# A change to a kernel

A Trainium2 kernel in Tile. Each change is traced through the code before it is run; then its result is given, and at the end why.

## The inputs

From the reference program:

~~~python
D_MODEL = 1024
BATCH = 1
SEQ = 1024
DEPTH = 1
CHUNK = 64
N_META = 16
Q_BLOCK = 128
N_PAD = Q_BLOCK - N_META
PREFIX = N_PAD + N_META
MIX_WIDTH = D_MODEL
RET_HEADS = 4
RET_DV = (MIX_WIDTH // 2) // RET_HEADS
RET_DK = RET_DV // 2
FOX_HEADS = 8
FOX_DH = (MIX_WIDTH // 2) // FOX_HEADS
D_FF = 2816
CONV_W = 3
ROPE_BASE = 10000.0
EPS = 1e-6
NEG = -1e30
RET_QK = RET_HEADS * RET_DK
RET_V = RET_HEADS * RET_DV
FOX_W = FOX_HEADS * FOX_DH
SPLIT_POINTS = (RET_QK, 2 * RET_QK, 2 * RET_QK + RET_V, 2 * RET_QK + 2 * RET_V,
                2 * RET_QK + 2 * RET_V + FOX_W, 2 * RET_QK + 2 * RET_V + 2 * FOX_W,
                2 * RET_QK + 2 * RET_V + 3 * FOX_W)
IN_WIDTH = 2 * RET_QK + 2 * RET_V + 3 * FOX_W + FOX_HEADS
kernel_name = "hymba_retention_fox_convffn_block"
_drawn_inputs = setup_inputs
def setup_inputs(seed: int = 0) -> dict:
    key = jax.random.key(seed)
    ks = jax.random.split(key, 13)
    f32 = jnp.float32
    return {
        "x": jax.random.normal(ks[0], (BATCH, SEQ, D_MODEL), f32),
        "meta_tokens": jax.random.normal(ks[1], (N_META, D_MODEL), f32),
        "attn_norm_g": 1.0 + 0.02 * jax.random.normal(ks[2], (DEPTH, D_MODEL), f32),
        "w_in": jax.random.normal(ks[3], (DEPTH, D_MODEL, IN_WIDTH), f32) * D_MODEL ** -0.5,
        "fox_forget_b": jax.random.uniform(ks[4], (DEPTH, FOX_HEADS), f32, 1.0, 5.0),
        "ret_norm_g": 1.0 + 0.02 * jax.random.normal(ks[5], (DEPTH, RET_V), f32),
        "w_out": jax.random.normal(ks[6], (DEPTH, MIX_WIDTH, D_MODEL), f32) * MIX_WIDTH ** -0.5,
        "ffn_norm_g": 1.0 + 0.02 * jax.random.normal(ks[7], (DEPTH, D_MODEL), f32),
        "w_up": jax.random.normal(ks[8], (DEPTH, D_MODEL, 2 * D_FF), f32) * D_MODEL ** -0.5,
        "conv_w": jax.random.normal(ks[9], (DEPTH, CONV_W, D_FF), f32) * CONV_W ** -0.5,
        "conv_b": 0.02 * jax.random.normal(ks[10], (DEPTH, D_FF), f32),
        "w_down": jax.random.normal(ks[11], (DEPTH, D_FF, D_MODEL), f32) * D_FF ** -0.5,
        "final_norm_g": 1.0 + 0.02 * jax.random.normal(ks[12], (D_MODEL,), f32),
    }
def setup_inputs(seed=0):
    import zlib
    import numpy as np
    out = dict(_drawn_inputs(seed))
    spreads = {}
    factors = {'attn_norm_g': 2.919,
     'ret_norm_g': 6.514,
     'ffn_norm_g': 4.136,
     'conv_b': 6.086,
     'final_norm_g': 2.891}
    for name, (base, spread) in spreads.items():
        noise = np.random.default_rng([zlib.crc32(name.encode()), seed]).standard_normal(out[name].shape)
        drawn = base * np.exp(spread * noise) if base else spread * noise
        out[name] = __import__('jax').numpy.asarray(drawn.astype(out[name].dtype))
    for name, factor in factors.items():
        out[name] = (out[name] * factor).astype(out[name].dtype)
    return out
~~~

## The kernel

This version passes the check below. Parts that the changes do not touch are left out, as marked.

~~~python
from contextlib import ExitStack, nullcontext
import numpy as np
import concourse.bass as bass
import concourse.tile as tile
from concourse import mybir
from concourse.bass import bass_isa
from concourse._compat import with_exitstack
F32 = mybir.dt.float32
F32R = mybir.dt.float32r
AF = mybir.ActivationFunctionType
ALU = mybir.AluOpType
PSUM = bass.MemoryType.PSUM
DRAM = bass.MemoryType.DRAM
P = 128
NM = 16
NF = 1024
NT = NM + NF
Q0 = 14
NQ = NT - Q0
KT = 8
NH_R = 4
NH_F = 8
NFT = 22
EPS = 1e-6
NEG = -1e30
CH_Q = [(0, 342), (342, 342), (684, 342)]
CX_T = [(0, 272), (272, 256), (528, 256), (784, 256)]
CX_Q = [(0, 258), (258, 256), (514, 256), (770, 256)]
TT = [(0, NM)] + [(NM + P * j, P) for j in range(8)]
KTILES = [(P * j, min(P, NT - P * j)) for j in range(9)]
S_AG, S_FG, S_LG, S_RG = 0, 8, 16, 24
S_CW, S_CB, S_FB, S_END = 28, 94, 116, 124
FX = {}
# ... lines 34 to 43 left out
CW = 272
XG = [0, NM + 256, NM+512, NM+768, NT]
# ... lines 46 to 50 left out
RV = 3
# ... lines 52 to 54 left out
NA = 6
NB_ = 0
RB = 2
# ... lines 58 to 68 left out
FCH = [(0, 512), (512, 256), (768, 256)]
SUME = [255, 0, 0]
OUTE = [127, 8, 66]
@with_exitstack
def tile_hymba_block(ctx, tc, xt, xn, wrv0, wrv1, wft, wout, wup, wdn, small, cst, rope, dtab, out):
    nc = tc.nc
    act, dve, pool, pe, sp = nc.scalar, nc.vector, nc.gpsimd, nc.tensor, nc.sync
    def f(t):
        return t.bitcast(F32)
    def mk(es, name, bufs=1, **kw):
        return es.enter_context(tc.tile_pool(name=name, bufs=bufs, reuse_waits="tile", **kw))
    cp = mk(ctx, "const")
    dr = ctx.enter_context(tc.tile_pool(name="dram", bufs=1, space=DRAM))
    eps_ = ExitStack()
    pj = mk(eps_, "psj", 3, space=PSUM)
    pq = mk(eps_, "psq", 3, space=PSUM)
    pv = mk(eps_, "psv", 2, space=PSUM)
    names = {id(pj): "psj", id(pq): "psq", id(pv): "psv"}
    mix_d = [dr.tile([P, NQ], F32, name=f"mix{k}") for k in range(KT)]
    def bank(pl):
        n = names[id(pl)]
        return pl.tile([P, 512], F32, tag=n, name=n)
    sm = cp.tile([P, S_END], F32, name="sm")
    idf = cp.tile([P, P], F32, name="idf")
    idr = cp.tile([P, P], F32R, name="idr")
    ones = cp.tile([P, 1], F32, name="ones")
    epsc = cp.tile([P, 1], F32, name="epsc")
# ... lines 96 to 100 left out
    def split(hi, lo, src, eng_lo):
        act.copy(hi, src)
        eng_lo.tensor_tensor(lo, src, f(hi), op=ALU.subtract)
    def rstd(d, n, src, scale, pl):
        pc, fc = (104, 10) if n == NT else (114, 9)
        ps = bank(pl)
        for c in range(fc):
            pe.matmul(ps[:pc, c:c + 1], lhsT=src[:, c::fc], rhs=ones, start=True, stop=True)
        r = cp.tile([P, 10], F32, tag="rst", name="rst", bufs=2)
        act.activation(r[:pc, :fc], ps[:pc, :fc], AF.Sqrt, bias=epsc[:pc], scale=scale)
        dve.reciprocal(r[:pc, :fc], r[:pc, :fc])
        sp.dma_start(d.rearrange("o (p c) -> (o p) c", c=fc), r[:pc, :fc])
    sp_ = mk(ctx, "st", 2)
    wa = ExitStack()
    xp = mk(wa, "xp")
    def xbuf(ci, name):
        return xp.tile([P, KT * 272 if ci == 0 else 2 * NQ], F32R, tag="x0" if ci == 0 else "xc", name=name,
                       bufs=2 if ci == 0 else 6)
    xc = [[xbuf(ci, f"x{e}{ci}")[:, :KT * (b - a)].rearrange("p (k n) -> p k n", k=KT) for e in "hl"]
          for ci, (a, b) in enumerate(zip(XG, XG[1:]))]
    def X(e, k, a, n):
        ci = max(i for i in range(4) if XG[i] <= a)
        return xc[ci][e][:, k, a - XG[ci]:a - XG[ci] + n]
    wb = ExitStack()
# ... lines 125 to 128 left out
    def stage(nm, dt=F32):
        return sp_.tile([P, NT], dt, tag="st", name=nm)
    def load_ft(name, eng_lo, after=None):
        off = FX[name]
        hs, ls = [], []
        for half in range(2):
            raw = wf.tile([P, 512], F32, tag="raw", name="f_raw", bufs=RB)
            with tc.issue_after(after.ins) if after is not None else nullcontext():
                sp.dma_start(raw, wft[:, off + half * 512:off + (half + 1) * 512])
            h = wg.tile([P, 4, P], F32R, tag="fh", name="f_hi")
# ... lines 139 to 144 left out
        hs, ls = unit
        pss = []
# ... lines 147 to 155 left out
        w_h, w_l = wt[k]
# ... lines 157 to 162 left out
        raw = pool_.tile([P, 520], F32, tag="raw", name="rv_raw", bufs=RV)
# ... lines 164 to 171 left out
        t1, t2, t3, t4 = [bb.tile([P, n], F32, tag=f"fg{i}", name=f"fg{i}") for i in range(4)]
        dve.scalar_tensor_tensor(t1, zf, -1.0, zf, op0=ALU.mult, op1=ALU.max)
        act.activation(t1, t1, AF.Exp, scale=-1.0)
        dve.tensor_scalar(t2, t1, 1.0, None, op0=ALU.add)
# ... lines 176 to 178 left out
        dve.tensor_tensor(t2, t2, t4, op=ALU.add)
# ... lines 180 to 182 left out
        dve.tensor_tensor(t1, t1, t2, op=ALU.mult)
        dve.tensor_scalar(t2, zf, 0.0, None, op0=ALU.min)
        dve.tensor_tensor(t2, t2, t1, op=ALU.subtract)
        tri = bb.tile([P, 2 * P], F32, tag="tri", name="tri")
        sp.dma_start(tri, cst[:, P:3 * P])
        ps = bank(pq)
# ... lines 189 to 219 left out
    def retention(p, wt, ps_first):
# ... lines 221 to 233 left out
        for b in range(4):
# ... lines 235 to 309 left out
            for s in range(2):
# ... lines 311 to 346 left out
                if b < 3:
# ... lines 348 to 353 left out
                    R = rss[s]
# ... lines 355 to 404 left out
    for _ in range(WARM):
        pe.matmul(bank(pv), lhsT=zt[:, 0:P], rhs=zt[:, P:], start=True, stop=True)
# ... lines 407 to 414 left out
        c0, c1 = XG[gi], XG[gi + 1]
# ... lines 416 to 424 left out
        tiles = TT[XT[gi]:XT[gi + 1]]
        n = len(tiles)
        r_ = rts[gi][:, XT[gi]:XT[gi] + n]
        for i, (t0, r) in enumerate(tiles):
# ... lines 429 to 431 left out
        act.activation(r_, r_, AF.Sqrt, bias=epsc, scale=1.0 / 1024)
# ... lines 433 to 457 left out
        ps = bank(pv)
# ... lines 459 to 468 left out
        for ps, (a, n) in proj_t(load_ft(f"rg{h}", (dve, pool)[GL[h]], lx[-1] if h == 0 else None), CX_Q, Q0):
# ... lines 470 to 478 left out
        raw, rc = stage("sraw")[:, :NQ], stage("src")[:, :NQ]
        sp.dma_start(raw, mix_d[k])
        sp.dma_start(rc, ro_d[k].to_broadcast([P, NQ]))
        pool.tensor_tensor(raw, raw, rc, op=ALU.mult)
        sp.dma_start(mixg_d[k], raw)
    EARLY = 6
    units_w = ["fq0", "fk0", "fv0", "fq1", "fk1", "fv1", "rg2", "fq2", "fk2", "fv2", "rg3", "fq3", "fk3", "fv3"] + [f"wo{d}" for d in range(KT)]
    raws, wts, qst, kst = {}, {}, {}, {}
    def w_dma(u):
        if u < len(units_w):
            nm = units_w[u]
            src = wout[int(nm[2])] if nm[:2] == "wo" else wft[:, FX[nm]:FX[nm] + KT * P]
            raws[u] = []
            for hf in range(2):
                n = (NA - 4) * P if nm[:2] == "wo" and int(nm[2]) < EARLY and hf else 512
                raw = wf.tile([P, 512], F32, tag="raw", name="f_raw", bufs=RB)
# ... lines 495 to 510 left out
    pO, pj = (mk(ef, n, 2, space=PSUM) for n in ("psO", "psD"))
# ... lines 512 to 518 left out
    HS = (slice(0, 64), slice(64, P))
# ... lines 520 to 543 left out
                h = wg.tile([P, 4, P], F32R, tag="fh", name="f_hi")
# ... lines 545 to 547 left out
    def v_tiles(vst, p, g0, g1):
        T = bank(pT)
# ... lines 550 to 552 left out
        for a, b, r in ((g0, min(g1, 8), P), (8, g1, NT - 8 * P)):
            if a < b:
                src = T[:r, (a - g0) * P:(b - g0) * P].rearrange("p (j s e) -> p j s e", s=2, e=64)
                hi, lo = vaH[p % 2][:r, a:b, 0::2, :], vaL[p % 2][:r, a:b, 0::2, :]
# ... lines 557 to 570 left out
    mt = {}
    def dense():
        late, c = [], 0
        def add(*x):
# ... lines 575 to 584 left out
        for u, nm in enumerate(units_w):
# ... lines 586 to 589 left out
            chunks = CX_Q if kind in ("fq", "rg") else CX_T
            t0 = Q0 if kind in ("fq", "rg") else 0
# ... lines 592 to 597 left out
            for ci, (a, n) in enumerate(chunks):
                ps = bank(pj)
                for k in range(KT):
                    w_h, w_l = (t[:, k % 4, :] for t in wts[u][k // 4])
# ... lines 602 to 624 left out
        for _, g in late:
# ... lines 626 to 630 left out
    def prep_k(h):
        p, s = divmod(h, 2)
        h_, o_ = HS[s], HS[1 - s]
# ... lines 634 to 643 left out
    def prep_q(h):
        p, s = divmod(h, 2)
        h_, o_ = HS[s], HS[1 - s]
# ... lines 647 to 651 left out
    def max_step(h, j):
        s = h % 2
        t0, R = KTILES[j]
        q_ = Q0 if j == 0 else 0
        w = min(NT, P * j + P)
        for ci, a in enumerate(range(0, w, 512)):
            n = min(512, w - a)
            last = a + n == w
# ... lines 660 to 672 left out
    def max_rows(h, m2):
        s = h % 2
        T = bank(pT)
# ... lines 676 to 682 left out
    def head_units(h):
        us = []
        for ci, (qs, qn) in enumerate(CHUNKS):
# ... lines 686 to 699 left out
    NU = len(units) // NH_F
    pt, po_ = {}, {}
    def part_s(t):
        h, ci, parts = units[t]
        s = h % 2
        ps = bank(pS)
        pf = fp.tile([P, 512], F32, tag="pf", name="pf", bufs=3)
        P2 = fp.tile([P, 2, 512], F32R, tag="P2", name="P2", bufs=4)
        spans = []
        for (i, q0, n, off) in parts:
            t0, r = KTILES[i]
# ... lines 711 to 726 left out
    def part_d(t):
        P2, pf, spans = pt[t]
# ... lines 729 to 731 left out
    def part_v(t):
        h, ci, parts = units[t]
# ... lines 734 to 737 left out
        if (h, ci) not in po_:
            po_[h, ci] = bank(pO)
        po = po_[h, ci]
        for x, (i, q0, n, off) in enumerate(parts):
# ... lines 742 to 750 left out
        h_, o_ = HS[s], HS[1 - s]
# ... lines 752 to 786 left out
    def load_m(k, m):
        raw = f(m)[:, 1, :]
# ... lines 789 to 793 left out
    hres = [dr.tile([P, NQ], F32, name=f"hres{d}") for d in range(EARLY)]
    hst = {}
    def h_load(d):
        if d < EARLY:
            hst[d] = stage("hst")[:, :NQ] if wA[0] is None else wA[0].tile([P, NQ], F32, tag="hst", name="hst", bufs=3)
            sp.dma_start(hst[d], xt[:, d * NT + Q0:(d + 1) * NT])
    def fill(u0):
        pss = {}
        def part(d, ci, ks, first, stop):
            if first:
                pss[ci] = bank(pj)
            ps, (a, n) = pss[ci], CH_Q[ci]
            for k in ks:
                w_h, w_l = (t[:, k % 4, :] for t in wts[u0 + d][k // 4])
                for i, (w_, hl) in enumerate(((w_h, 0), (w_h, 1), (w_l, 0))):
                    pe.matmul(ps[:, :n], lhsT=w_, rhs=mt[k][:, hl, a:a + n],
                              start=(first and k == ks[0] and i == 0), stop=(stop and k == ks[-1] and i == 2))
                    yield 160
            if stop:
                dve.tensor_tensor(hst[d][:, a:a + n], ps[:, :n], hst[d][:, a:a + n], op=ALU.add)
        h_load(0)
        w_dma(u0 + 1)
        for d in range(EARLY):
            h_load(d + 1)
            if d == 0:
                yield from part(d, 0, range(4), True, False)
                yield from part(d, 1, range(4), True, False)
                split_m(4)
                split_m(5)
                yield from part(d, 0, range(4, 6), False, True)
                yield from part(d, 1, range(4, 6), False, True)
            else:
                yield from part(d, 0, range(6), True, True)
                w_split(u0 + d + 1)
                w_dma(u0 + d + 2)
                yield from part(d, 1, range(6), True, True)
# ... lines 830 to 832 left out
            yield from part(d, 2, range(6), True, True)
            sp.dma_start(hres[d], hst[d])
        w_split(u0 + EARLY + 1)
    wA, wb_done = [None], [False]
    ENG = {mybir.EngineType.PE, mybir.EngineType.DVE, mybir.EngineType.Activation, mybir.EngineType.Pool}
    LAG = 3
    so = ExitStack()
    dn = dense()
    done = [0]
    def run(upto):
        while done[0] < upto:
            c = next(dn, 0)
# ... lines 845 to 847 left out
    U = KT * 9 * 160
    V = U
    F = EARLY * 9 * NA * 160
# ... lines 851 to 858 left out
    with tc.manual_schedule(engines=ENG):
        for s_ in range(2):
            rs_ = fp.tile([P, NQ], F32, tag="o", name="rss", bufs=2)
            head_sum(2 + s_, rs_, sqs[s_], slice(0, NQ))
# ... lines 863 to 879 left out
        for t in range(len(units) + LAG):
            h, at = divmod(t, NU)
            if h < 7:
                want = GOAL[h] + (GOAL[h + 1] - GOAL[h]) * (at + 1) // NU
# ... lines 884 to 886 left out
            if h == 6 and at == 4:
                fqs.close()
                wA[0] = mk(fqs, "wA", side="right")
            if h == 6 and at == 4:
                m7 += [mt[7][:, 0, :], mt[7][:, 1, :]]
            if h == 6 and at == 12:
                load_m(6, mt[6])
            if h == 7 and at == 4:
# ... lines 895 to 899 left out
            if 0 < h and at == 6:
                norm1(h - 1)
            if 0 < h and at == 10:
                norm2(h - 1)
            if t < len(units):
                if h < 7:
                    if at == 0 and h > 0:
                        prep_q(h + 1)
                    if at == 1 and h > 0:
                        prep_k(h + 1)
                    for j in range(9):
                        if SPLIT[j] == at:
                            max_step(h + 1, j)
                    if at == SPLIT[8]:
                        m2 = max_end(h + 1)
                    if at == SPLIT[8] + 1:
                        max_rows(h + 1, m2)
            run(want)
            if t - LAG >= 0:
                part_v(t - LAG)
        run(1 << 50)
# ... lines 921 to 939 stand in the diff
        wh = wo.tile([P, CK], F32R, tag="eh", name="wo_h", bufs=2)
# ... lines 941 to 948 stand in the diff
                w_h, w_l = (w_[:, (k - NA) * P:(k - NA + 1) * P] for w_ in w)
# ... lines 950 to 1092 stand in the diff
                pool.tensor_tensor(ot, ot, prs, op=ALU.mult)
# ... lines 1094 to 1128 stand in the diff
    t = np.arange(NT)
    ang = ((t + 112).astype(np.float32)[:, None] * inv[None, :]).astype(np.float32).astype(f64)
    cos, sin = np.cos(ang), np.sin(ang)
    blk0 = np.where(t < NM, NM, NM + 256 * ((t - NM) // 256))
    gam = 1.0 - 2.0 ** (-5.0 - np.arange(NH_R))
    rope = np.zeros((2, P, 9, 384), np.float32)
    for p in range(2):
        ws = [gam[2 * p + s] ** (t - blk0) for s in range(2)]
        ws += [gam[2 * p + s] ** (blk0 + 256 - t) * 0.125 for s in range(2)]
        cw = np.stack([w[:, None] * cos for w in ws], 1)
        sw = np.stack([np.stack([-w[:, None] * sin, w[:, None] * sin], 1) for w in ws], 1)
        row = np.concatenate([cw.reshape(NT, 128), sw.reshape(NT, 256)], 1)
        for j, (t0, r) in enumerate(TT):
            rope[p, :r, j] = row[t0:t0 + r]
    dtab = np.zeros((NH_R, P, 514), np.float32)
    n = np.arange(P)
    for h in range(NH_R):
# ... lines 1146 to 1148 left out
        same = (k // 64) == (q // 64)
        dtab[h, :, 0:128] = gi * np.where(q >= k, 1.0, np.where(same, g ** (2.0 * np.maximum(k - q, 0)), 0.0))
        dtab[h, :, 128:256] = gi
        k, q = np.arange(NM)[:, None], np.arange(Q0, Q0 + 258)[None, :]
# ... lines 1153 to 1157 left out
    return cst, rope.reshape(2, P, 9 * 384), dtab
def _pack(inputs):
    a = {k: np.asarray(v) for k, v in inputs.items()}
    tr = lambda w: w.reshape(-1, P, w.shape[1]).transpose(1, 0, 2)
    xt = tr(np.concatenate([a["meta_tokens"], a["x"][0]], 0).T)
    W = a["w_in"][0]
    c = lambda s, n: list(range(s, s + n))
    pk = lambda cols: tr(W[:, cols]).reshape(P, -1)
    rv = [pk(c(128 * p, 128) + c(256 + 128 * p, 128) + (c(3072, 8) if p == 0 else []) + c(512 + 256 * p, 256))
          for p in range(2)]
# ... lines 1168 to 1174 stand in the diff
                        + [v(a["conv_w"][0][i]) for i in range(3)]
                        + [v(a["conv_b"][0]), np.broadcast_to(a["fox_forget_b"][0], (P, 8))], 1)
    cst, rope, dtab = _tables()
    ar = {"xt": xt.reshape(P, -1), "xn": np.concatenate([a["meta_tokens"], a["x"][0]], 0), "wrv0": rv[0], "wrv1": rv[1], "wft": wft, "wout": wo, "wup": wu, "wdn": wd, "small": sm,
          "cst": cst, "rope": rope, "dtab": dtab}
    return {k: np.ascontiguousarray(x) for k, x in ar.items()}
def kernel(**inputs):
# ... lines 1182 to 1186 left out
    o = nc.dram_tensor("out_0_dram", (NF, NF), F32, kind="ExternalOutput").ap()
# ... lines 1188 to 1191 left out
    return np.ascontiguousarray(got.T).reshape(1, NF, NF)
~~~

## The check

Each version is built for the chip and then run in the instruction-level simulator with its race detector on. The run must end, and the outputs must be finite and agree with the reference within bounds. A version can fail by a data race, a semaphore race, a deadlock, NaN or inf, wrong values, a read of memory that it has not written, or a refusal by the build. The simulator fills memory that was never written with NaN and refuses most reads of bytes that still belong to an earlier tile. Tile gives a tile its slot at its first write; tiles of one tag take their slots in the order in which the code first writes them, while other ready work may be reordered; a deadlock over slots is found when the kernel is built.

## Change 1, to the kernel above

~~~diff
--- before.py
+++ after.py
@@ -921,19 +921,30 @@
     fqs.close()
     fa.close()
     ef.close()
-    pj = mk(ctx, "psj", 3, space=PSUM)
-    pq = mk(ctx, "psq", 3, space=PSUM)
-    pv = mk(ctx, "psv", 2, space=PSUM)
-    names.update({id(pj): "psj", id(pq): "psq", id(pv): "psv"})
-    hr_ = mk(ctx, "hr", side="right")
-    H = [hr_.tile([P, NQ], F32, name=f"H{d}") for d in range(KT)]
-    fh = ExitStack()
-    hp = mk(fh, "hp", side="right")
-    hss = [hp.tile([P, 2, NQ], F32R, name=f"hs{d}") for d in range(KT)]
-    wo = mk(fh, "wo", side="right")
-    acc2 = stage("acc2")[:, :NQ]
+    pa, pb, pc, px = (mk(ctx, n, 2, space=PSUM) for n in ("psa", "psb", "psc", "psx"))
+    names.update({id(pa): "psa", id(pb): "psb", id(pc): "psc", id(px): "psx"})
+    PAIR = ((0, 514, 258, 2), (514, 512, 256, 0))
     ORD = (6, 7, 0, 1, 2, 3, 4, 5)
+    SEQ = (("A11", "B11"), ("S2", "T2"), ("A12", "B21"), ("S3", "T3"), ("S1", "T1"), ("A22", "T4"), ("S4", "B22"))
     CK = (KT - NA) * P
+    KH = NFT // 2
+    bo, ho, hz = (ExitStack() for _ in range(3))
+    b0 = mk(bo, "b0", side="right")
+    h1 = mk(ho, "h1", side="right")
+    wo = mk(ho, "wo", side="right")
+    h0 = mk(hz, "h0", side="right")
+    Hp = [(h0, h1)[p].tile([P, KT, PAIR[p][1]], F32, name=f"Hp{p}") for p in range(2)]
+    hsave = [dr.tile([P, NQ], F32, name=f"hs{d}") for d in range(KT)]
+    ops = [{}, {}]
+    def b_tile(p, nm):
+        if p == 0:
+            ops[p][nm] = b0.tile([P, 2, 4, 258 if nm in ("B11", "B21") else 256], F32R, name=f"B0{nm}")
+        else:
+            n = 256
+            t = xp.tile([P, KT * 272], F32R, tag="x0", name=f"B1{nm}", bufs=2) if nm == "B11" else \
+                xp.tile([P, 2 * NQ], F32R, tag="xc", name=f"B1{nm}", bufs=6)
+            ops[p][nm] = t[:, :8 * n].rearrange("p (h k n) -> p h k n", h=2, k=4)
+        return ops[p][nm]
     def load_w(d):
         raw = wo.tile([P, CK], F32, tag="eraw", name="wo_raw", bufs=2)
         sp.dma_start(raw, wout[d][:, NA * P:])
@@ -941,8 +952,10 @@
         wl = wo.tile([P, CK], F32R, tag="el", name="wo_l", bufs=2)
         split(wh, wl, raw, pool)
         return wh, wl
-    def rest_mm(di, d, w):
-        pss = [bank(pj if di % 2 == 0 else pq) for _ in CH_Q]
+    def rest_mm(p, di, d, w):
+        c0, cw, _, _ = PAIR[p]
+        ch = [(0, 258), (258, 256)] if p == 0 else [(0, 512)]
+        pss = [bank((pa, pb)[di % 2]) for _ in ch]
         k0 = NA if d < EARLY else 0
         for k in range(k0, KT):
             if d < EARLY:
@@ -950,143 +963,457 @@
             else:
                 w_h, w_l = (w_[:, k % 4, :] for w_ in w[k // 4])
             for i, (w_, hl) in enumerate(((w_h, 0), (w_h, 1), (w_l, 0))):
-                for ps, (a, n) in zip(pss, CH_Q):
-                    pe.matmul(ps[:, :n], lhsT=w_, rhs=mt[k][:, hl, a:a + n],
+                for ps, (a, n) in zip(pss, ch):
+                    pe.matmul(ps[:, :n], lhsT=w_, rhs=mt[k][:, hl, c0 + a:c0 + a + n],
                               start=(k == k0 and i == 0), stop=(k == KT - 1 and i == 2))
-        return pss
-    def rest_h(d, pss):
-        for ps, (a, n) in zip(pss, CH_Q):
-            dve.tensor_tensor(H[d][:, a:a + n], ps[:, :n], H[d][:, a:a + n], op=ALU.add)
-        act.activation(hss[d][:, 0, :], H[d], AF.Copy, scale=sm[:, S_FG + d:S_FG + d + 1])
-    def rest_l(d):
-        dve.scalar_tensor_tensor(hss[d][:, 1, :], H[d], sm[:, S_FG + d:S_FG + d + 1], f(hss[d])[:, 0, :],
-                                 op0=ALU.mult, op1=ALU.subtract)
-    def rest_s(d):
+            if k == KT // 2:
+                yield None
+        yield pss, ch
+    accs = [None, None]
+    def rest_h(p, d, r):
+        c0, cw, _, _ = PAIR[p]
+        for ps, (a, n) in zip(*r):
+            hsl = Hp[p][:, d, a:a + n]
+            dve.tensor_tensor(hsl, ps[:, :n], hsl, op=ALU.add)
+        sp.dma_start(hsave[d][:, c0:c0 + cw], Hp[p][:, d, :])
         if d == ORD[0]:
-            act.activation(acc2, H[d], AF.Square)
+            accs[p] = stage("acc")[:, :cw] if p == 0 else wo.tile([P, 512], F32, name="acc1")
+            act.activation(accs[p], Hp[p][:, d, :], AF.Square)
         else:
-            sq = stage("sq3")[:, :NQ]
-            act.activation(sq, H[d], AF.Square)
-            (pool if d in (0, 2) else dve).tensor_tensor(acc2, acc2, sq, op=ALU.add)
-    def up_w(ft):
-        hs, ls = [], []
-        for half in range(2):
-            raw = wu.tile([P, 1024], F32, tag="raw", name="u_raw", bufs=2)
-            h = wu.tile([P, 4, 2, P], F32R, tag="uh", name="u_hi")
-            l = wu.tile([P, 4, 2, P], F32R, tag="ul", name="u_lo")
-            sp.dma_start(raw, wup[ft, :, half * 1024:(half + 1) * 1024])
-            split(h.rearrange("p a b c -> p (a b c)"), l.rearrange("p a b c -> p (a b c)"), raw, pool)
-            hs.append(h)
-            ls.append(l)
-            if ft == 0:
+            sq = stage("sq3")[:, :cw] if p == 0 else bank(px)
+            act.activation(sq, Hp[p][:, d, :], AF.Square)
+            (dve, pool)[p == 0].tensor_tensor(accs[p], sq, accs[p], op=ALU.add)
+    on = wo.tile([P, P], F32, name="on")
+    def norm(p):
+        starts = [0, 128, 256, 384] + ([386] if p == 0 else [])
+        ps = bank(px)
+        m = len(starts)
+        for j, s_ in enumerate(starts):
+            pe.matmul(ps[:, j:j + 1], lhsT=accs[p][:, s_:s_ + P], rhs=ones, start=True, stop=True)
+        r = wo.tile([P, 5], F32, tag="fr", name="fr", bufs=2)[:, :m]
+        act.activation(r, ps[:, :m], AF.Sqrt, bias=epsc, scale=1.0 / 1024)
+        dve.reciprocal(r, r)
+        dgs = []
+        for j in range(m):
+            dgs.append(wo.tile([P, P], F32, tag="dg", name="dg", bufs=3))
+            dve.tensor_scalar(dgs[-1], idf, r[:, j:j + 1], None, op0=ALU.mult)
+            if j == 2:
                 yield
-        yield hs, ls
-    def up_mm(w, ab, pss, chunks, t0):
-        hs, ls = w
-        for ki, k in enumerate(ORD):
-            wh_, wl_ = hs[k // 4][:, k % 4, ab, :], ls[k // 4][:, k % 4, ab, :]
-            for i, (w_, hl) in enumerate(((wh_, 0), (wh_, 1), (wl_, 0))):
-                for ps, (a, n) in zip(pss, chunks):
-                    pe.matmul(ps[:, :n], lhsT=w_, rhs=hss[k][:, hl, t0 + a:t0 + a + n],
-                              start=(ki == 0 and i == 0), stop=(ki == KT - 1 and i == 2))
-    rb2d = dr.tile([1, NQ], F32, name="rb2_d")
-    ew = []
-    with tc.manual_schedule(engines=ENG):
-        for d in ORD:
-            sp.dma_start(H[d], hres[d] if d < EARLY else xt[:, d * NT + Q0:(d + 1) * NT])
-        for di, d in enumerate(ORD):
-            if di in (0, 1):
-                ew.append(load_w(di))
-                w = wts[units_w.index(f"wo{d}")]
-            else:
-                w = ew.pop(0)
-            pss = rest_mm(di, d, w)
-            if 1 < di and di < EARLY:
-                ew.append(load_w(di))
-            rest_h(d, pss)
-            if di:
-                rest_l(ORD[di - 1])
-                rest_s(ORD[di - 1])
-            if di == 1:
-                wb.close()
-                wu = mk(fh, "wu", 2, side="right")
-                w0 = up_w(0)
-            if di in (4, 5):
-                next(w0)
-        rest_l(ORD[-1])
-        pa0 = [bank(pj) for _ in CH_Q]
-        w0 = next(w0)
-        up_mm(w0, 0, pa0, CH_Q, 0)
-        rest_s(ORD[-1])
-        rstd(rb2d, NQ, acc2, 1.0 / 1024, pv)
-    wa.close()
-    fw = mk(ctx, "fw")
-    rb2 = fw.tile([P, NQ], F32, name="rb2")
-    sp.dma_start(rb2, rb2d.to_broadcast([P, NQ]))
-    def up(ft):
-        if ft == 0:
-            w, pa = w0, pa0
+        pr = bank(px)
+        for j in range(m):
+            o_ = pr[:, j * P:(j + 1) * P] if j < 4 else ps[:, P:2 * P]
+            pe.matmul(o_, lhsT=on, rhs=dgs[j], start=True, stop=True)
+        yield [(pr, 0, 512)] + ([(ps[:, 2 * P - 2:2 * P], 512, 2)] if p == 0 else [])
+    def build(p, prs):
+        c0, cw, n, off = PAIR[p]
+        H_ = Hp[p]
+        c2 = cw - 256
+        def hn(d):
+            for ps, a, w in prs:
+                h = H_[:, d, a:a + w]
+                dve.scalar_tensor_tensor(h, h, sm[:, S_FG + d:S_FG + d + 1], ps[:, :w], op0=ALU.mult, op1=ALU.mult)
+        def hi(t, src):
+            act.copy(t[:, 0], src)
+        def lo(t, src, eng):
+            eng.tensor_tensor(t[:, 1], src, f(t[:, 0]), op=ALU.subtract)
+        half = lambda i, c, w=256: H_[:, 4 * i:4 * i + 4, c:c + w]
+        B11, B12, B21, B22 = (half(i, c) for i in range(2) for c in (off, c2))
+        def raw(nm, i, c, w):
+            t = b_tile(p, nm)
+            src = half(i, c, w)
+            hi(t, src)
+            lo(t, src, pool)
+        def tsub(nm, x, y):
+            v = stage(nm)[:, :1024].rearrange("p (k n) -> p k n", k=4)
+            dve.tensor_tensor(v, x, y, op=ALU.subtract)
+            return v
+        def tput(nm, v):
+            t = b_tile(p, nm)
+            hi(t, v)
+            lo(t, v, dve)
+        for d in range(2):
+            hn(d)
+        yield
+        for d in range(2, 4):
+            hn(d)
+        raw("B11", 0, 0, n)
+        yield
+        T1 = tsub("T1", B12, B11)
+        hn(4)
+        yield
+        for d in range(5, 8):
+            hn(d)
+        yield
+        T2 = tsub("T2", B22, T1)
+        tput("T2", T2)
+        yield
+        raw("B21", 1, 0, n)
+        tput("T1", T1)
+        yield
+        T3 = tsub("T3", B22, B12)
+        tput("T3", T3)
+        yield
+        T4 = tsub("T4", B21, T2)
+        tput("T4", T4)
+        yield
+        raw("B22", 1, c2, 256)
+        yield
+    raws = {}
+    def raw_load(ft, pl):
+        raws[ft] = [pl.tile([P, 2, 512], F32, tag="uraw", name="u_raw", bufs=2) for _ in range(2)]
+        for hf in range(2):
+            sp.dma_start(raws[ft][hf].rearrange("p a b -> p (a b)"), wup[ft, :, hf * 1024:(hf + 1) * 1024])
+    srcs, units_u = {}, {}
+    def sums(ft, nm):
+        r0, r1 = raws[ft]
+        A = {"A11": r0[:, 0], "A21": r0[:, 1], "A12": r1[:, 0], "A22": r1[:, 1]}
+        s_ = srcs.setdefault(ft, dict(A))
+        t = Wr.tile([P, 512], F32, tag=nm, name=nm)
+        x, y, o = {"S1": ("A21", "A22", ALU.add), "S2": ("S1", "A11", ALU.subtract),
+                   "S3": ("A11", "A21", ALU.subtract), "S4": ("A12", "S2", ALU.subtract)}[nm]
+        pool.tensor_tensor(t, s_[x], s_[y], op=o)
+        s_[nm] = t
+    def split_u(t, src, eng):
+        act.copy(t[:, 0], src)
+        eng.tensor_tensor(t[:, 1], src, f(t[:, 0]), op=ALU.subtract)
+    def unit(ft, i):
+        nm = SEQ[i][0]
+        t = Wu.tile([P, 2, 512], F32R, tag="unit", name="unit", bufs=5)
+        split_u(t, srcs[ft][nm], dve)
+        units_u[ft, i] = t
+    BK = {}
+    def prod(ft, i, p):
+        nm = SEQ[i][1]
+        n = 258 if p == 0 and i in (0, 2) else 256
+        key = (ft, p, "ababcbc"[i])
+        new = i in (0, 1, 4)
+        if new:
+            BK[key] = bank({"a": pa, "b": pb, "c": pc}[key[2]])
+        ps = BK[key]
+        w, o = units_u[ft, i], ops[p][nm]
+        for k in range(4):
+            for j, (wi, hl) in enumerate(((0, 0), (0, 1), (1, 0))):
+                pe.matmul(ps[:, :n], lhsT=w[:, wi, k * P:(k + 1) * P], rhs=o[:, hl, k, :],
+                          start=(new and k == 0 and j == 0), stop=(k == 3 and j == 2), skip_group_check=not new)
+    s1t, ats, bts = {}, {}, {}
+    def post(ft, i, p):
+        c0, _, n, off = PAIR[p]
+        B_ = lambda x: BK[ft, p, x][:, off if x == "a" else 0:][:, :256]
+        fr = 512 * p
+        if i == 0:
+            s1t[p] = Wu.tile([P, 256], F32, tag=f"s1{p}", name="s1")
+            act.copy(s1t[p], B_("a"))
+        elif i == 1:
+            if p == 0:
+                ats[ft] = Wu.tile([P, NQ], F32, tag="at", name="at")
+            at = ats[ft]
+            dve.tensor_tensor(at[:, c0 + n:c0 + n + 256], B_("b"), s1t[p], op=ALU.add)
+        elif i == 2:
+            act.copy(ats[ft][:, c0:c0 + n], BK[ft, p, "a"][:, :n])
+        elif i == 3:
+            if p == 0:
+                bts[ft] = Wu.tile([P, NF], F32, tag="bt", name="bt")
+            dve.tensor_tensor(bts[ft][:, fr + 256:fr + 512], B_("b"), s1t[p], op=ALU.add)
+        elif i == 4:
+            x = bts[ft][:, fr + 256:fr + 512]
+            dve.tensor_tensor(x, B_("c"), x, op=ALU.add)
+        elif i == 5:
+            dve.tensor_tensor(bts[ft][:, fr:fr + 256], B_("b"), s1t[p], op=ALU.add)
         else:
-            w = next(up_w(ft))
-            pa = [bank(pj) for _ in CH_Q]
-            up_mm(w, 0, pa, CH_Q, 0)
-        at = fw.tile([P, NQ], F32, tag="at", name="at")
-        for ps, (a, n) in zip(pa, CH_Q):
-            dve.tensor_tensor(at[:, a:a + n], ps[:, :n], rb2[:, a:a + n], op=ALU.mult)
+            x = ats[ft][:, c0 + n:c0 + n + 256]
+            dve.tensor_tensor(x, B_("c"), x, op=ALU.add)
+    cas, us = {}, {}
+    def conv1(ft):
+        at = ats[ft]
         cw = [sm[:, S_CW + 22 * i + ft:S_CW + 22 * i + ft + 1] for i in range(3)]
-        ca = fw.tile([P, NF], F32, tag="ca", name="ca")
+        ca = cas[ft] = stage("ca")[:, :NF]
         act.activation(ca, at[:, 0:NF], AF.Copy, scale=cw[0])
         dve.scalar_tensor_tensor(ca, at[:, 1:1 + NF], cw[1], ca, op0=ALU.mult, op1=ALU.add)
         dve.scalar_tensor_tensor(ca, at[:, 2:2 + NF], cw[2], ca, op0=ALU.mult, op1=ALU.add)
+    u_d = {nm: dr.tile([KH, P, 512], F32, name=f"u{nm}") for nm in ("B11", "B12", "B21", "B22", "T1", "T2", "T3", "T4")}
+    s_d = {nm: dr.tile([KH, P, 512], F32, name=f"w{nm}") for nm in ("S1", "S2", "S3", "S4")}
+    old = {}
+    def t_load(kt):
+        old[kt] = po_s.tile([P, 2, 512], F32, tag="old", name="old")
+        sp.dma_start(old[kt][:, 0], u_d["T1"][kt])
+        sp.dma_start(old[kt][:, 1], u_d["B12"][kt])
+    def conv2(ft):
+        ca = cas.pop(ft)
         act.activation(ca, ca, AF.Silu, bias=sm[:, S_CB + ft:S_CB + ft + 1])
-        chb = [(0, 512), (512, 512)]
-        pb = [bank(pv) for _ in chb]
-        up_mm(w, 1, pb, chb, 2)
-        bt = fw.tile([P, NF], F32, tag="bt", name="bt")
-        for ps, (a, n) in zip(pb, chb):
-            dve.tensor_tensor(bt[:, a:a + n], ps[:, :n], rb2[:, 2 + a:2 + a + n], op=ALU.mult)
-        dve.tensor_tensor(bt, bt, ca, op=ALU.mult)
-        u = fw.tile([P, 2, NF], F32R, tag="u", name="u", bufs=2)
-        act.copy(u[:, 0, :], bt)
-        dve.tensor_tensor(u[:, 1, :], bt, f(u)[:, 0, :], op=ALU.subtract)
-        wraw = fw.tile([P, 1024], F32, tag="draw", name="d_raw")
-        sp.dma_start(wraw, wdn[ft])
-        wh = fw.tile([P, 1024], F32R, tag="dh", name="d_hi", bufs=2)
-        wl = fw.tile([P, 1024], F32R, tag="dl", name="d_lo", bufs=2)
-        split(wh, wl, wraw, pool)
-        return u, wh, wl
-    def down(sts, c0, n, d):
-        ps = bank(pq)
-        for i, (u, wh, wl) in enumerate(sts):
-            w_h, w_l = wh[:, d * P:(d + 1) * P], wl[:, d * P:(d + 1) * P]
-            pe.matmul(ps[:, :n], lhsT=w_h, rhs=u[:, 0, c0:c0 + n], start=(i == 0), stop=False)
-            pe.matmul(ps[:, :n], lhsT=w_h, rhs=u[:, 1, c0:c0 + n], start=False, stop=False)
-            pe.matmul(ps[:, :n], lhsT=w_l, rhs=u[:, 0, c0:c0 + n], start=False, stop=(i == len(sts) - 1))
-        hsl = H[d][:, 2 + c0:2 + c0 + n]
-        dve.tensor_tensor(hsl, hsl, ps[:, :n], op=ALU.add)
-    prev = []
-    for ft in range(NFT):
-        prev.append(up(ft))
-        if 0 < ft < NFT - 1:
-            for d in range(KT):
-                for c0 in (0, 512):
-                    down(prev[:1], c0, 512, d)
-            prev.pop(0)
-    fh.close()
-    es = mk(ctx, "es", 2, side="right")
-    on = es.tile([P, P], F32, name="on", bufs=1)
-    pool.memset(on, 1.0)
-    outs = []
-    def emit(c0, n, ci, pr):
-        if OUTE[ci]:
-            prs = es.tile([P, 512], F32, tag="prs", name="prs")[:, :n]
-            act.copy(prs, pr)
-        m = 512 // n
-        for d in range(KT):
+        u = us[ft] = po_s.tile([P, 2, 512], F32, tag="u", name="u", bufs=2)
+        dve.tensor_tensor(u.rearrange("p a b -> p (a b)"), bts.pop(ft), ca, op=ALU.mult)
+        hi = ft // KH
+        kt = ft % KH
+        for t_ in range(2):
+            sp.dma_start(u_d[f"B{1 + hi}{1 + t_}"][kt], u[:, t_])
+    def tsum(ft):
+        u = us.pop(ft)
+        kt = ft % KH
+        def one(nm, x, y):
+            tg = "T2" if nm == "T1" else nm
+            t = po_s.tile([P, 512], F32, tag=f"{tg}o", name=f"{nm}o")
+            dve.tensor_tensor(t, x, y, op=ALU.subtract)
+            sp.dma_start(u_d[nm][kt], t)
+            return t
+        if ft < KH:
+            one("T1", u[:, 1], u[:, 0])
+        else:
+            o = old.pop(kt)
+            t2 = one("T2", u[:, 1], o[:, 0])
+            one("T3", u[:, 1], o[:, 1])
+            one("T4", u[:, 0], t2)
+    sdt = {}
+    def sd_load(ft):
+        kt, hf = divmod(ft, 2)
+        sdt[0] = sd_buf[:, 0:1024].rearrange("p (a b) -> p a b", a=4)
+        sdt[1] = sd_buf[:, 1024:2048].rearrange("p (a b) -> p a b", a=4)
+        for i in range(2):
+            for dh in range(2):
+                sp.dma_start(sdt[0][:, 2 * i + dh], wdn[kt + KH * i][:, 512 * dh + 256 * hf:512 * dh + 256 * hf + 256])
+    def sd_sum(ft):
+        kt, hf = divmod(ft, 2)
+        A11, A21, A12, A22 = (sdt[0][:, i] for i in range(4))
+        S1, S2, S3, S4 = (sdt[1][:, i] for i in range(4))
+        pool.tensor_tensor(S1, A21, A22, op=ALU.add)
+        pool.tensor_tensor(S2, S1, A11, op=ALU.subtract)
+        pool.tensor_tensor(S3, A11, A21, op=ALU.subtract)
+        pool.tensor_tensor(S4, A12, S2, op=ALU.subtract)
+        for nm, t in zip(("S1", "S2", "S3", "S4"), (S1, S2, S3, S4)):
+            sp.dma_start(s_d[nm][kt][:, 256 * hf:256 * hf + 256], t)
+    DSEQ = (("A11", "B11"), ("S2", "T2"), ("A12", "B21"), ("S3", "T3"), ("S1", "T1"), ("A22", "T4"), ("S4", "B22"))
+    d_raw, d_units, d_next = {}, {}, [0]
+    dp = [None, None]
+    def d_src(nm, kt):
+        if nm[0] == "A":
+            return wdn[kt + KH * (int(nm[2]) - 1)][:, 512 * (int(nm[1]) - 1):512 * int(nm[1])]
+        return (s_d if nm[0] == "S" else u_d)[nm][kt]
+    def d_load(g):
+        if g < 7 * KH and g not in d_raw:
+            i, kt = divmod(g, KH)
+            pl, tg, nb = (Wr, "uraw", 2) if g < 2 else (dp[0], "draw", 6)
+            d_raw[g] = pl.tile([P, 2, 512], F32, tag=tg, name="d_raw", bufs=nb)
+            for x in range(2):
+                sp.dma_start(d_raw[g][:, x], d_src(DSEQ[i][x], kt))
+    def d_unit():
+        g, x = divmod(d_next[0], 2)
+        if g >= 7 * KH:
+            return
+        d_next[0] += 1
+        if x == 0:
+            d_load(g)
+        i, kt = divmod(g, KH)
+        pl, nb = (Wu, 5) if g < 2 else (dp[1], 12)
+        t = pl.tile([P, 2, 512], F32R, tag="unit", name="d_u", bufs=nb)
+        split_u(t, d_raw[g][:, x], dve)
+        d_units[g, x] = t
+        if x == 1:
+            d_raw.pop(g)
+            if dp[0] is not None:
+                d_load(g + 5)
+    X = Y = None
+    def d_mm(g, j, c, n, new):
+        i, kt = divmod(g, KH)
+        a_, b_ = d_units[g, 0], d_units[g, 1]
+        ps = (X, Y)[i in (1, 3, 5)][j]
+        for m, (wi, hl) in enumerate(((0, 0), (0, 1), (1, 0))):
+            pe.matmul(ps[:, c:c + n], lhsT=a_[:, wi, j * P:(j + 1) * P], rhs=b_[:, hl, c:c + n],
+                      start=(new and m == 0), stop=(kt == KH - 1 and m == 2), skip_group_check=i in (2, 3, 5, 6))
+    wz = ExitStack()
+    LA = 3
+    with tc.manual_schedule(engines=ENG):
+        pool.memset(on, 1.0)
+        small = [d for d in ORD if d < EARLY] * 2
+        ew = [load_w(small.pop(0)) for _ in range(2)]
+        def h_loads(p):
+            c0, cw, _, _ = PAIR[p]
+            for d in ORD:
+                sp.dma_start(Hp[p][:, d, :], hres[d][:, c0:c0 + cw] if d < EARLY else
+                             xt[:, d * NT + Q0 + c0:d * NT + Q0 + c0 + cw])
+        def wo_w(d):
+            return ew.pop(0) if d < EARLY else wts[units_w.index(f"wo{d}")]
+        h_loads(0)
+        for di, d in enumerate(ORD):
+            *_, r = rest_mm(0, di, d, wo_w(d))
+            if d < EARLY:
+                ew.append(load_w(small.pop(0)))
+            rest_h(0, d, r)
+            if di == 1:
+                h_loads(1)
+        *_, r = rest_mm(1, 0, 6, wo_w(6))
+        nrm = norm(0)
+        next(nrm)
+        rest_h(1, 6, r)
+        mm = rest_mm(1, 1, 7, wo_w(7))
+        next(mm)
+        bld = build(0, next(nrm))
+        r = next(mm)
+        next(bld)
+        next(bld)
+        rest_h(1, 7, r)
+        wb.close()
+        Wr = mk(wz, "Wr")
+        raw_load(0, Wr)
+        for di, d in enumerate(ORD[2:], 2):
+            *_, r = rest_mm(1, di, d, wo_w(d))
+            if small:
+                ew.append(load_w(small.pop(0)))
+            next(bld, None)
+            if di == 4:
+                next(bld)
+            rest_h(1, d, r)
+            if di == 3:
+                sums(0, "S1")
+                sums(0, "S2")
+        for _ in bld:
+            pass
+        hz.close()
+        Wu = mk(wz, "Wu")
+        unit(0, 0)
+        prod(0, 0, 0)
+        nrm = norm(1)
+        next(nrm)
+        unit(0, 1)
+        sums(0, "S3")
+        sums(0, "S4")
+        prod(0, 1, 0)
+        bld = build(1, next(nrm))
+        sd_buf = xp.tile([P, KT * 272], F32, tag="x0", name="sd", bufs=2)
+        unit(0, 2)
+        post(0, 0, 0)
+        next(bld)
+        next(bld)
+        unit(0, 3)
+        lastp = [(1, 0)]
+        for x, (i, p) in enumerate([(2, 0), (3, 0), (4, 0), (0, 1), (1, 1), (5, 0), (2, 1), (6, 0),
+                                    (3, 1), (4, 1), (5, 1), (6, 1)]):
+            prod(0, i, p)
+            post(0, *lastp.pop())
+            next(bld, None)
+            if x == 0:
+                unit(0, 4)
+            if x == 3:
+                unit(0, 5)
+            if x == 4:
+                unit(0, 6)
+            if x == 7:
+                for _ in bld:
+                    pass
+                ho.close()
+                po_ = mk(bo, "po", side="right")
+                raw_load(1, po_)
+                sums(1, "S1")
+                sums(1, "S2")
+            if x >= 9:
+                unit(1, x - 9)
+            if x == 10:
+                sums(1, "S3")
+            lastp.append((i, p))
+        po_s = po_
+        sd_load(0)
+        for ft in range(1, NFT):
+            pl = (Wr, po_s)
+            for i in range(7):
+                for p in range(2):
+                    prod(ft, i, p)
+                pf, pi = (ft, i - 1) if i else (ft - 1, 6)
+                if (pf, pi) == (0, 6):
+                    post(0, *lastp.pop())
+                else:
+                    for p in range(2):
+                        post(pf, pi, p)
+                if i == 0:
+                    conv1(ft - 1)
+                    if ft + 1 < NFT:
+                        raw_load(ft + 1, pl[(ft + 1) % 2])
+                    if ft >= KH:
+                        t_load(ft - KH)
+                if i == 1:
+                    conv2(ft - 1)
+                    sums(ft, "S4")
+                if i == 2:
+                    tsum(ft - 1)
+                if i == 5:
+                    sd_sum(ft - 1)
+                    sd_load(ft)
+                g = 7 * ft + i + LA
+                if g < 7 * NFT:
+                    unit(*divmod(g, 7))
+                else:
+                    d_unit()
+                if ft + 1 < NFT:
+                    if i in (3, 4, 6):
+                        sums(ft + 1, {3: "S1", 4: "S2", 6: "S3"}[i])
+        post(NFT - 1, 6, 0)
+        post(NFT - 1, 6, 1)
+        conv1(NFT - 1)
+        conv2(NFT - 1)
+        tsum(NFT - 1)
+        sd_sum(NFT - 1)
+        bo.close()
+        do = ExitStack()
+        dp[0] = mk(do, "dr", side="right")
+        dp[1] = mk(do, "du", side="right")
+        for g in range(2, 6):
+            d_load(g)
+        H2 = [xp.tile([P, 2 * NQ], F32, tag="xc", name=f"H{i}", bufs=6)[:, :2 * NF].rearrange("p (a n) -> p a n", a=2)
+              for i in range(4)]
+        H = [H2[d % 4][:, d // 4] for d in range(KT)]
+        H0, H1 = slice(0, 512), slice(512, NF)
+        X = [bank(pl) for pl in (pa, pa, pc, pc)]
+        Y = [bank(pl) for pl in (pb, pb, px, px)]
+        s1d = {}
+        def d_post(i, j):
+            ps = (X, Y)[i in (1, 3, 5)][j]
+            if i == 0:
+                if j % 2 == 0:
+                    s1d[j] = Wu.tile([P, NF], F32, tag="bt", name="s1d") if j else Wu.tile([P, NQ], F32, tag="at", name="s1d")
+                    s1d[j], s1d[j + 1] = s1d[j][:, 0:512], s1d[j][:, 512:1024]
+                act.copy(s1d[j], ps)
+                for d, c in ((j, H1), (4 + j, H0), (4 + j, H1)):
+                    pool.tensor_tensor(H[d][:, c], H[d][:, c], s1d[j], op=ALU.add)
+                return
+            for d, c in {1: [(j, H1)], 2: [(j, H0)], 3: [(4 + j, H1)], 4: [(4 + j, H1)], 5: [(4 + j, H0)]}[i]:
+                dve.tensor_tensor(H[d][:, c], ps, H[d][:, c], op=ALU.add)
+        es = None
+        acs = {}
+        def sq_add(ci, d):
+            c0, n = FCH[ci]
+            hsl = H[d][:, c0:c0 + n]
+            if ci not in acs:
+                acs[ci] = es.tile([P, n], F32, name=f"ac{ci}")
+                act.activation(acs[ci], hsl, AF.Square)
+            else:
+                sq = es.tile([P, 512], F32, tag="sq4", name="sq4", bufs=4)[:, :n]
+                act.activation(sq, hsl, AF.Square)
+                (pool if ci == 0 else dve).tensor_tensor(acs[ci], acs[ci], sq, op=ALU.add)
+        prd = {}
+        def f_norm(ci):
+            c0, n = FCH[ci]
+            m = n // P
+            ps = (pb, px)[ci % 2].tile([P, 512], F32, tag=("psb", "psx")[ci % 2], name="nps")
+            for j in range(m):
+                pe.matmul(ps[:, j:j + 1], lhsT=acs[ci][:, j * P:(j + 1) * P], rhs=ones, start=True, stop=True)
+            r = es.tile([P, 4], F32, tag="fr", name="fr", bufs=3)[:, :m]
+            act.activation(r, ps[:, :m], AF.Sqrt, bias=epsc, scale=1.0 / 1024)
+            dve.reciprocal(r, r)
+            pr = (pb, px)[ci % 2].tile([P, 512], F32, tag=("psb", "psx")[ci % 2], name="pr")[:, :n]
+            for j in range(m):
+                dg = es.tile([P, P], F32, tag="dg", name="dg", bufs=4)
+                dve.tensor_scalar(dg, idf, r[:, j:j + 1], None, op0=ALU.mult)
+                pe.matmul(pr[:, j * P:(j + 1) * P], lhsT=on, rhs=dg, start=True, stop=True)
+            prd[ci] = [pr, None]
+            if OUTE[ci]:
+                prd[ci][1] = es.tile([P, n], F32, name=f"prs{ci}")
+                act.copy(prd[ci][1], pr)
+        fo = {}
+        def f_emit(ci, d):
+            c0, n = FCH[ci]
+            pr, prs = prd[ci]
+            m = 512 // n
             if d % m == 0:
-                o2 = es.tile([P, m, n], F32, tag=f"fo{n}", name="fo", bufs=8)
-            ot = o2[:, d % m, :]
-            hsl = H[d][:, 2 + c0:2 + c0 + n]
+                fo[ci] = es.tile([P, m, n], F32, tag="fo", name="fo", bufs=8)
+            ot = fo[ci][:, d % m, :]
+            hsl = H[d][:, c0:c0 + n]
             g = sm[:, S_LG + d:S_LG + d + 1]
             if OUTE[ci] & (1 << d):
                 act.activation(ot, hsl, AF.Copy, scale=g)
@@ -1094,35 +1421,57 @@
             else:
                 dve.scalar_tensor_tensor(ot, hsl, g, pr, op0=ALU.mult, op1=ALU.mult)
             if d % m == m - 1:
-                sp.dma_start(out[(d + 1 - m) * P:(d + 1) * P, c0:c0 + n].rearrange("(a p) n -> p a n", p=P), o2)
-    for ci, (c0, n) in enumerate(FCH):
-        ac = es.tile([P, 512], F32, tag="ac", name="ac3")[:, :n]
+                sp.dma_start(out[(d + 1 - m) * P:(d + 1) * P, c0:c0 + n].rearrange("(a p) n -> p a n", p=P), fo[ci])
+        NL = 3
+        for g in range(7 * KH):
+            i, kt = divmod(g, KH)
+            if i < 6 or kt < KH - NL:
+                for j in range(4):
+                    d_mm(g, j, 0, 512, i in (0, 1, 4) and kt == 0)
+            if i and kt == 0:
+                for j in range(4):
+                    d_post(i - 1, j)
+            if i == 0 and kt < KT:
+                sp.dma_start(H[kt], hsave[kt][:, 2:])
+            if i == 1 and kt == 4:
+                wz.close()
+                es = mk(do, "es")
+                on = es.tile([P, P], F32, name="on2")
+                pool.memset(on, 1.0)
+            if i == 5 and 2 <= kt < 10:
+                if kt < 6:
+                    sq_add(0, kt - 2)
+                elif kt < 10:
+                    sq_add(1, kt - 2)
+                    sq_add(2, kt - 2)
+            if i == 6:
+                if kt in (1, 2):
+                    sq_add(0, 2 + 2 * kt)
+                    sq_add(0, 3 + 2 * kt)
+                if kt == 3:
+                    f_norm(0)
+                if 4 <= kt < 8:
+                    f_emit(0, 2 * kt - 8)
+                    f_emit(0, 2 * kt - 7)
+            for _ in range(3):
+                if d_next[0] < 2 * (g + 5):
+                    d_unit()
+        for hf in range(2):
+            for j in range(4):
+                for g in range(7 * KH - NL, 7 * KH):
+                    d_mm(g, j, 256 * hf, 256, False)
+                hsl = H[j][:, 512 + 256 * hf:768 + 256 * hf]
+                dve.tensor_tensor(hsl, X[j][:, 256 * hf:256 * hf + 256], hsl, op=ALU.add)
+                sq_add(1 + hf, j)
+                if hf and j == 1:
+                    f_norm(1)
         for d in range(KT):
-            down(prev, c0, n, d)
-            hsl = H[d][:, 2 + c0:2 + c0 + n]
-            if d == 0:
-                act.activation(ac, hsl, AF.Square)
-            else:
-                sq = es.tile([P, 512], F32, tag="sq4", name="sq4", bufs=4)[:, :n]
-                act.activation(sq, hsl, AF.Square)
-                last = (pool if SUME[ci] & (1 << d) else dve).tensor_tensor(ac, ac, sq, op=ALU.add)
-        ps = bank(pj)
-        m = n // P
-        for j in range(m):
-            pe.matmul(ps[:, j:j + 1], lhsT=ac[:, j * P:(j + 1) * P], rhs=ones, start=True, stop=True)
-        r = es.tile([P, 4], F32, tag="fr", name="fr")[:, :m]
-        act.activation(r, ps[:, :m], AF.Sqrt, bias=epsc, scale=1.0 / 1024)
-        dve.reciprocal(r, r)
-        pr = bank(pv)[:, :n]
-        for j in range(m):
-            dg = es.tile([P, P], F32, tag="dg", name="dg", bufs=4)
-            dve.tensor_scalar(dg, idf, r[:, j:j + 1], None, op0=ALU.mult)
-            pe.matmul(pr[:, j * P:(j + 1) * P], lhsT=on, rhs=dg, start=True, stop=True)
-        outs.append((c0, n, ci, pr))
-        if ci in (0, len(FCH) - 1):
-            while outs:
-                with tc.issue_after(last.ins):
-                    emit(*(outs.pop(0)))
+            f_emit(1, d)
+        f_norm(2)
+        for d in range(KT):
+            f_emit(2, d)
+        do.close()
+        wa.close()
 def _tables():
     f64 = np.float64
     inv = (np.float32(1.0) / (np.float32(10000.0) ** (np.arange(32, dtype=np.float32) / np.float32(32)))).astype(np.float32)
@@ -1168,7 +1517,7 @@
     base = {"rg": 1024, "fq": 1536, "fk": 2048, "fv": 2560}
     wft = np.concatenate([pk(c(base[n[:2]] + 128 * int(n[2]), 128)) for n in FX], 1)
     wo = a["w_out"][0].reshape(8, P, 8, P).transpose(2, 1, 0, 3).reshape(8, P, 1024)
-    wu = a["w_up"][0].reshape(8, P, 2, NFT, P).transpose(3, 1, 0, 2, 4).reshape(NFT, P, 2048)
+    wu = a["w_up"][0].reshape(2, 4, P, 2, NFT, P).transpose(4, 2, 0, 3, 1, 5).reshape(NFT, P, 2048)
     wd = a["w_down"][0].reshape(NFT, P, 1024)
     v = lambda x: x.reshape(-1, P).T
     sm = np.concatenate([v(a["attn_norm_g"][0]), v(a["ffn_norm_g"][0]), v(a["final_norm_g"]), v(a["ret_norm_g"][0])]
~~~

### Trace

1. Hunks, in order.
 - Tail setup: PSUM becomes `psa`, `psb`, `psc`, `psx`, two banks each. `Hp`, the operand pool `b0`, `hsave` and `b_tile` replace `H`/`hss`.
 - `rest_mm`/`rest_h`: two token pairs of 514 and 512 columns. Squares go to `st` for p=0 and, past `ORD[0]`, to `bank(px)` for p=1.
 - `norm`/`build`: rstd broadcast into PSUM, H scaled in place, B and T operands built.
 - Up projection: seven-product scheme (`SEQ`, `sums`, `unit`, `prod`, `post`), u and T sums to DRAM.
 - Down projection: `s_d`, `d_load`, `d_unit`, `d_mm`, `d_post`.
 - Final norm: `sq_add`, `f_norm`, `f_emit`. Then `_pack`: `wu` is reordered.

2. `wu` layout. `reshape(2, 4, P, 2, NFT, P).transpose(4, 2, 0, 3, 1, 5)` gives (ft, p, k-half, ab, k4, col), and 2·4·128 = 1024, 2·22·128 = 5632. `r0[:, 0]` is then k-half 0 of a, `r0[:, 1]` k-half 0 of b. That matches `"A11": r0[:, 0], "A21": r0[:, 1], "A12": r1[:, 0], "A22": r1[:, 1]`. Correct.

3. Algebra of the seven products. T4 is `B21 - T2`, so A22·T4 is added. Bank a holds P1, then P1+P2 = C11. Bank b holds P6, +P7, +P4. Bank c holds P5, then +P3.
 `post` 1 makes P6+P1 and `post` 6 adds P5+P3: C12. `post` 3 and 4 make P6+P7+P1+P5: C22. `post` 5 makes C21. All four agree with Winograd's form. For p=0, B11 is 258 wide with `off` 2, B12 starts at 258; at columns 0:258 and 258:514 are covered. p=1 covers 514:770 and 770:1026.

4. Do the reads of partial sums come before the next accumulation? In trip ft, `post(ft, i-1)` follows `prod(ft, i)`: post 1 at i=2 precedes product 3 into b; post 3 at i=4 precedes product 5; post 4 at i=5 precedes product 6 into c. New a banks at ft+1, i=0 need post 2, written at i=3. The order holds, and the start flag is true only on the first product of each bank.

5. `unit` slots, 5 in `Wu`. For ft=0, unit 5 is written at x=3 after `prod(0, 0, 1)` frees unit 0; unit 6 at x=4 after `prod(0, 1, 1)`; `unit(1, 0)` at x=9 after unit 2's last use at x=6. At ft=1, i=2, unit 5 needs `unit(1, 0)`, used at i=0. The last trip switches to `d_unit` from i=4. No stall.

6. `st` slots, 2, during `build`. T1 and T2 hold both; T3 is written after `tput("T1", T1)`, T4 after `tput("T3", T3)`. p=0's `acc` has been consumed by `norm(0)` by then. This holds.

7. `psx` slots, 2. The tenants in written order:
 - `norm(0)` takes `ps = bank(px)` and, on its second resume, `pr = bank(px)`. That fills both slots.
 - It yields `[(pr, 0, 512)] + ([(ps[:, 2 * P - 2:2 * P], 512, 2)] if p == 0 else [])`. For p=0, `hn(d)` therefore reads both tiles for each d from 0 to 7.
 Question: is anything else given a `psx` tile before `hn(7)`?

8. The calls after `bld = build(0, next(nrm))`: `r = next(mm)`, `next(bld)`, `next(bld)`, `rest_h(1, 7, r)`. The first `next(bld)` runs `hn(0)`, `hn(1)`. The second runs `hn(2)`, `hn(3)` and `raw("B11", ...)`. `hn(4)` belongs to the third resume and `hn(5..7)` to the fourth, both inside the later loop over `ORD[2:]`.
 `rest_h(1, 7, r)` has d=7, not `ORD[0]`=6, so it takes the else branch: `sq = stage("sq3")[:, :cw] if p == 0 else bank(px)`. With p=1 this is a third `psx` tile while the first two still have readers to come.

9. Can the third tile get a slot? Its first write is `act.activation(sq, Hp[p][:, d, :], AF.Square)`. It needs `ps` or `pr` of `norm(0)` released, and both have `hn(7)` as a late reader. `hn` runs on `dve`.
 The next instruction of `rest_h` is `(dve, pool)[p == 0].tensor_tensor(accs[p], sq, accs[p], op=ALU.add)`. For p=1, `p == 0` is False, index 0, so it is `dve`, and it reads `sq`. It is written ahead of `hn(4)` to `hn(7)` on the same engine.
 Cycle: ScalarE square of d=7 waits for a `psx` slot; the slot waits for VectorE's `hn(7)`; `hn(7)` stands behind VectorE's add; the add waits for the square. If the written order is kept on VectorE and ScalarE, neither can overtake.

10. Could the scheduler hoist `hn(4..7)` ahead of the add? They do not depend on the add as data. The block is under `with tc.manual_schedule(engines=ENG)` and `ENG` contains DVE and Activation, which points to the written order being kept. A free schedule might escape; the manual block is there to prevent one. The next trip, di=2, runs `hn(4)` before `rest_h(1, 0, r)`, also before `hn(7)`, so the same need would recur once even if d=7 got through.

11. Could `ps` be free early? Its rstd columns are read by the Sqrt, but columns 254:256 carry the broadcast for tokens 512 and 513 and are read in every `hn` of p=0. It is not free. `pr` is likewise read in full.

12. Remaining places.
 - Pool nesting: `hz`, `ho`, `bo` on the right close in the reverse of opening; `wz` closes before `es` opens on the left, `do` before `wa`. Consistent.
 - Down weights: `sdt[0]` index 2i+dh gives A11, A21, A12, A22, as unpacked. `d_src` agrees.
 - `draw`, 6 slots: g=2..5 preloaded, g=6 and 7 added before g=2 is needed again. `du`, 12 slots, at most about five g ahead. These fit.
 - Space: right-hand pools at the start sum to about 101 KB against about 104 KB before (`hr`, `hp`, `wo`). With `Wu` open the printed pools come near 206,400 bytes of about 212,800, and `const` is only partly printed (lines 96 to 100), so the total cannot be formed.

13. Ranking. The `psx` cycle of steps 7 to 9 follows from printed lines and holds in the written order on every run; it is over slots, so the build should meet it. The space total stays only a possibility. The arithmetic elsewhere closes. The forecast is a deadlock: the square for p=1, d=7 wants a third `psx` bank while `norm(0)` still holds both.

Verdict before the run: it deadlocks (chance of passing: 8 in 100).

### Result

The version deadlocked.

~~~text
DeadlockException: Deadlock detected!
Tile wo_raw_8053 (needed by I-8054, InstDMACopy from kernel.py::950) is waiting for a slot of tag 'eraw' of pool 'wo' (bufs=2); all of that tag's slots are held by wo_raw_8003, wo_raw_8025.
Tile u_raw_8468 (needed by I-8470, InstDMACopy from kernel.py::1065) is waiting for a slot of tag 'uraw' of pool 'Wr' (bufs=2); all of that tag's slots are held by u_raw_7992, u_raw_7993.
Tile psx_7984 (needed by I-7985, InstActivation from kernel.py::984) is waiting for a slot of tag 'psx' (without tag= or offset=, a tile's tag is its name) of pool 'psx' (bufs=2); all of that tag's slots are held by psx_7917, psx_7956.
If the tiles on a line above must be live at the same time, raise bufs= for their tag or give some of them another tag.
  line 1537, in kernel: with tile.TileContext(nc, schedule_with_timeline_sim=True) as tc:
~~~

## Trying a fix

Steps 7 to 9 found it: `psx_7984`, needed by `InstActivation` at line 984, is the `sq` of `rest_h(1, 7, r)`; `psx_7917` and `psx_7956` are `ps` and `pr` of `norm(0)`, awaiting `hn(7)`. All `hn` calls must precede it; draining only `hn(4)` would not suffice.

~~~diff
--- before.py
+++ after.py
@@ -1250,4 +1250,6 @@
         next(bld)
         next(bld)
+        next(bld)
+        next(bld)
         rest_h(1, 7, r)
         wb.close()
~~~

Four resumes put `hn(0)` to `hn(7)` ahead of the square, so both `psx` tiles can be released. T1 takes one `st` slot earlier, which no p=1 `rest_h` needs. The `next(bld)` at di=4 becomes the eighth resume, before the generator ends at the tenth. The `eraw` and `uraw` waits look like followers of the stall. What remains is the space total with `Wu` open, and a later fault that the deadlock hid. Chance of passing: 69 in 100.

The patched version passed the check.

The pass confirms that releasing both tiles before the request removes the deadlock, and that the space and later phases hold in the simulator; the patched version was not run on a chip. The patch cures the fault for the check. It gives up spreading `hn(4)` to `hn(7)` over the next trips, so `rest_h(1, 7, r)` stands behind them. "All `hn` calls must precede it" is too strict in two ways. With the square in `px`, the `hn` calls need only stand before the VectorE add that reads `sq`: the square could be written ahead of them and wait on ScalarE, since no `hn` depends on it. With the square in `bank(pc)`, they need not be moved at all.

## Why change 1 failed

The deciding rule comes from the message: a tile waits while all slots of its tag are held. It becomes a cycle when the holders' last reader stands, on an engine whose written order a manual schedule keeps, behind an instruction that needs the waiting tile. Before the change these lines were safe: the squares used `st` tiles, and the row statistics were broadcast through DRAM into the SBUF tile `rb2`, so the broadcast held no PSUM tile and no square asked for one.

On a chip. The build stops while the instructions are being ordered, so no program exists and nothing reaches a chip.

The trace in hindsight. Steps 7 to 9 decided it and hold. Step 10 rested on a reading of what `manual_schedule` does; the deadlock agrees with it, since no reordering escaped. The patched version passes with the same SBUF pools, so the space of step 12 fits. Its pass also supports the algebra, slot counts and pool order of steps 2 to 6 and 12 for that run. No second fault showed.

To carry over. When a scratch tile moves to a tag, in PSUM or in SBUF, whose slots later-written code still reads, here a suspended generator, list that tag's tenants in written order and find each one's last reader. Under a manual schedule, when all slots of the tag are held, a request written before the holders' last readers deadlocks if each reader's engine must first run work that needs the new tile.
